# A change to a kernel

A Trainium2 kernel in raw Bass. Each change is traced through the code before it is run; then its result is given, and at the end why.

## The inputs

From the reference program:

~~~python
D_MODEL = 1024
BATCH = 1
SEQ = 512
DEPTH = 1
D_INNER = 2 * D_MODEL
D_ATTN = D_INNER // 2
D_SSM = D_INNER - D_ATTN
SB_HEAD_DIM = 64
SB_HEADS = D_ATTN // SB_HEAD_DIM
SSM_HEAD_DIM = 64
SSM_HEADS = D_SSM // SSM_HEAD_DIM
SSM_GROUPS = 2
SSM_STATE = 128
CONV_WIDTH = 4
SSD_CHUNK = 128
Q_BLOCK = 128
NORM_EPS = 1e-6
D_XBC = D_SSM + 2 * SSM_GROUPS * SSM_STATE
D_PROJ = 4 * D_ATTN + D_XBC + SSM_HEADS + D_SSM
DT_MIN = 1e-3
DT_MAX = 1e-1
DEPTH_2 = 2
N_MIXERS = 2
RWKV_HEAD = 64
RWKV_HEADS = D_MODEL // RWKV_HEAD
DECAY_LORA = 64
AAA_LORA = 64
MV_LORA = 32
GATE_LORA = 160
GN_EPS = 64e-5
N_RWKV_BRANCHES = 6
ATT_HEADS = 16
QK_HEAD = 64
V_HEAD = 64
Q_LORA = 256
KV_LORA = 128
IDX_HEADS = 8
IDX_DIM = 64
TOPK_MAX = 256
DSA_IN = Q_LORA + KV_LORA + IDX_DIM + IDX_HEADS
REL_BUCKETS = 32
REL_MAX_DIST = 128
D_FF = 2816
CONV_W = 3
DN_ALPHA = (2 * DEPTH_2) ** 0.25
DN_BETA = (8 * DEPTH_2) ** -0.25
LN_EPS = 1e-5
_drawn_inputs = setup_inputs
def setup_inputs(seed=0):
    out = dict(first_inputs(seed))
    for name, value in second_inputs(seed + 1).items():
        if name != "x":
            out[name + "_2"] = value
    return out
def setup_inputs(seed=0):
    import zlib
    import numpy as np
    out = dict(_drawn_inputs(seed))
    spreads = {}
    factors = {'conv_b': 6.389,
     'd_skip': 3.56,
     'rwkv_w1_2': 4.648,
     'rwkv_w2_2': 4.692,
     'rwkv_a0_2': 5.624,
     'rwkv_k_k_2': 8.0,
     'rwkv_k_a_2': 4.902,
     'rwkv_lnx_g_2': 8.0,
     'rwkv_lnx_b_2': 8.0,
     'dsa_q_norm_g_2': 8.0,
     'dsa_kv_norm_g_2': 8.0,
     'dsa_kidx_g_2': 8.0,
     'dsa_kidx_b_2': 8.0,
     'ffn_conv_b_2': 6.081}
    for name, (base, spread) in spreads.items():
        noise = np.random.default_rng([zlib.crc32(name.encode()), seed]).standard_normal(out[name].shape)
        drawn = base * np.exp(spread * noise) if base else spread * noise
        out[name] = jnp.asarray(drawn.astype(out[name].dtype))
    for name, factor in factors.items():
        out[name] = (out[name] * factor).astype(out[name].dtype)
    return out
~~~

## The kernel

This version passes the check below. Parts that the changes do not touch are left out, as marked.

~~~python
import numpy as np
import concourse.bass as bass
from concourse import mybir
from contextlib import ExitStack
P = 128
T = 512
D = 1024
KT = D // P
NB = T // P
HD = 64
H = D // HD
D_SSM = 1024
# ... lines 13 to 21 left out
C0 = float(np.exp(-0.5))
BAND = T + P
# ... lines 24 to 75 left out
def program(nc, A, out, stop=None, dump=None):
# ... lines 77 to 85 left out
    def sem(name):
        section.append(nc.alloc_semaphore(name))
        return section[-1]
# ... lines 89 to 92 left out
    with ctx:
        F = [sb(f"act{i}", [P, KT, T]) for i in range(5)]
# ... lines 95 to 97 left out
        small = sb("small", [P, 256])
        mod = sb("mod", [P, 24])
        stat = sb("stat", [P, 2, T])
# ... lines 101 to 117 left out
        PS = ctx.enter_context(nc.psum_tensor("banks", [P, 8, T], f32))
        late = sb("late", [P, SB_N])
        aux = sb("aux", [P, 3584])
        ctx.callback(give_up, 0)
        restore("first")
        def col(name, i):
            return cols[:, COL_AT[name] + i:COL_AT[name] + i + 1]
        def mat(name):
            return squares[:, MAT_AT[name] * P:MAT_AT[name] * P + P]
# ... lines 127 to 129 left out
        def planned(array, n_tiles, k_tiles, n_cols=P):
# ... lines 131 to 158 left out
        weight_used = nc.alloc_semaphore("weight_used")
        stored = nc.alloc_semaphore("out_stored")
        at = {"issued": 0, "used": 0, "ahead": 0}
        def next_chunk(pe):
            i = at["used"]
            pe.wait_ge(weight_loaded[i % RING], 16 * (i // RING + 1))
            at["used"] += 1
            at["ahead"] = max(0, at["ahead"] - 1)
            return ring[:, i % RING, :]
# ... lines 168 to 170 left out
                def _(pe):
                    for p in programs:
                        p["tensor"](pe)
                @block.vector
                def _(dve):
                    for p in programs:
                        p["vector"](dve)
                @block.scalar
                def _(act):
                    for p in programs:
                        p["scalar"](act)
                @block.sync
                def _(sp):
                    stream(sp)
        def gemm_program(name, n_tiles, k_tiles, rhs, evac, n_cols=P, prepare=None, rhs_ready=None):
            per = -(-k_tiles // 8)
            first = at["used"] + at["ahead"]
            at["ahead"] += per * n_tiles
            names = list(evac)
            taken = {e: sem(name + "_taken_by_" + e) for e in names}
            who = lambda n: names[n % len(names)]
            nth = lambda n: n // len(names) + 1
            prepared = sem(name + "_prepared") if prepare else None
# ... lines 194 to 216 left out
            def vector(dve):
                if prepare:
                    for k in range(k_tiles):
                        prepare(k).then_inc(prepared, 1)
                if "dve" in evac:
                    run("dve", dve)
            return {"tensor": tensor, "vector": vector, "scalar": scalar}
        def gemm(*args, **kw):
            run_stage(gemm_program(*args, **kw))
        def split_program(name, k_tiles, rhs, evac, prepare=None, rhs_ready=None):
            x_high, x_low, w_high, w_low = open_split(name, 7, 2)
            first = at["used"] + at["ahead"]
            at["ahead"] += k_tiles
            (e, take), = evac.items()
            xh_made, xl_made, wh_made, wl_made, prepared, complete = (
# ... lines 232 to 280 left out
        def split_chain(name, *jobs):
            x_high, x_low, w_high, w_low = open_split(name, 7, 2)
            first = at["used"] + at["ahead"]
            steps = [(job, k) for job in jobs for k in range(job["k_tiles"])]
            begins = [sum(job["k_tiles"] for job in jobs[:g]) for g in range(len(jobs) + 1)]
            at["ahead"] += len(steps)
            xh_made, xl_made, wh_made, wl_made, prepared, complete, taken = (
# ... lines 288 to 295 left out
                    last = k == job["k_tiles"] - 1
# ... lines 297 to 312 left out
            def take_all(eng, g):
                for n in range(8):
# ... lines 315 to 318 left out
                    jobs[g]["take"](eng, n, PS[:, n, :]).then_inc(taken, 1)
            def scalar(act):
                for s, (job, k) in enumerate(steps):
                    i = first + s
                    act.wait_ge(weight_loaded[i % RING], 16 * (i // RING + 1))
                    if s >= 2:
                        act.wait_ge(weight_used, i - 1)
                    nc.scalar.copy(w_high[:, s % 2, :], ring[:, i % RING, :]).then_inc(wh_made, 1)
                    if job.get("prepare"):
                        act.wait_ge(prepared, n_prepared[s])
                    if job.get("ready"):
                        job["ready"](act, k)
                    nc.scalar.copy(x_high[:, s % 2, :], job["rhs"](k)).then_inc(xh_made, 1)
                    for g in range(len(jobs) - 1):
                        if s == begins[g + 1] and jobs[g]["by"] == "act":
                            take_all(act, g)
                if jobs[-1]["by"] == "act":
                    take_all(act, len(jobs) - 1)
            def vector(dve):
                def prepare(s):
                    if s < len(steps) and steps[s][0].get("prepare"):
                        if s >= 8:
                            dve.wait_ge(xh_made, s - 7)
                            dve.wait_ge(xl_made, s - 7)
                        steps[s][0]["prepare"](steps[s][1]).then_inc(prepared, 1)
                prepare(0)
                for s, (job, k) in enumerate(steps):
                    prepare(s + 1)
                    dve.wait_ge(wh_made, s + 1)
                    nc.vector.tensor_tensor(w_low[:, s % 2, :], ring[:, (first + s) % RING, :], w_high[:, s % 2, :].bitcast(f32), ALU.subtract).then_inc(wl_made, 1)
                    dve.wait_ge(xh_made, s + 1)
                    nc.vector.tensor_tensor(x_low[:, s % 2, :], job["rhs"](k), x_high[:, s % 2, :].bitcast(f32), ALU.subtract).then_inc(xl_made, 1)
                    for g in range(len(jobs) - 1):
                        if s == begins[g + 1] and jobs[g]["by"] == "dve":
# ... lines 353 to 359 stand in the diff
        def stream(sp):
            while at["issued"] < min(len(plan), at["used"] + RING):
                i = at["issued"]
                src, w = plan[i]
                if i >= RING:
                    sp.wait_ge(weight_used, i - RING + 1)
                sp.dma_start(ring[:, i % RING, 0:w], src).then_inc(weight_loaded[i % RING], 16)
                at["issued"] += 1
        def norm_program(name, x, n_tiles, n_channels, eps, gain, write, centered=False, bias=None, scratch=None, turn=0):
            summed, squared, eps_set, fixed = sem(name + "_summed"), sem(name + "_squared"), sem(name + "_eps_set"), sem(name + "_fixed")
            centred, rooted, scaled, shifted = sem(name + "_centred"), sem(name + "_rooted"), sem(name + "_scaled"), sem(name + "_shifted")
            sq = scratch
            means, squares_sum, root, eps_col = PS[:, 4 + 2 * turn, :], PS[:, 5 + 2 * turn, :], stat[:, turn, :], small[:, 250 + turn:251 + turn]
            sums = 1 if centered else 0
            def tensor(pe):
                if centered:
                    for i in range(n_tiles):
                        mm = nc.tensor.matmul(means, mat("ones"), x(i), start=i == 0, stop=i == n_tiles - 1)
                    mm.then_inc(summed, 1)
                for i in range(n_tiles):
                    pe.wait_ge(squared, i + 1)
                    mm = nc.tensor.matmul(squares_sum, mat("ones"), sq(i), start=i == 0, stop=i == n_tiles - 1)
                mm.then_inc(summed, 1)
            def scalar(act):
                for i in range(n_tiles):
                    if centered:
                        act.wait_ge(centred, i + 1)
                    nc.scalar.activation(sq(i), x(i), ACT.Square, scale=n_channels ** -0.5).then_inc(squared, 1)
                act.wait_ge(eps_set, 1)
                act.wait_ge(summed, sums + 1)
                nc.scalar.activation(root, squares_sum, ACT.Abs_reciprocal_sqrt, bias=eps_col).then_inc(rooted, 1)
                if bias is not None:
                    for i in range(n_tiles):
                        act.wait_ge(scaled, i + 1)
# ... lines 394 to 420 left out
        def loads(name, pairs):
            loaded = sem(name)
            with nc.Block() as block:
                @block.scalar
                def _(act):
                    for dst, src in pairs:
                        act.dma_start(dst, src).then_inc(loaded, 16)
                    act.wait_ge(loaded, 16 * len(pairs))
                @block.sync
                def _(sp):
                    stream(sp)
        def copy_act(dst):
            return lambda eng, n, bank: nc.scalar.copy(dst(n), bank)
# ... lines 434 to 442 left out
                    def _(sp):
                        sp.dma_start(dump, ap).then_inc(w, 16)
                        for i in range(RING):
                            sp.wait_ge(weight_loaded[i], 16 * len(range(i, at["issued"], RING)))
                        sp.wait_ge(w, 16)
                raise Stop
        def rows(t):
            return lambda i: t[:, i, :]
# ... lines 451 to 455 left out
        squared, summed, rooted, fixed, eps_set = (sem("norm_in_" + n) for n in ("squared", "summed", "rooted", "fixed", "eps_set"))
        scaled, shifted = sem("norm_in_scaled"), sem("norm_in_shifted")
        root, fix, eps_col, sq = stat[:, 0, :], stat[:, 1, :], small[:, 250:251], F[3]
# ... lines 459 to 702 left out
            def _(sp):
                stream(sp)
        restore("after_sb")
        checkpoint("o", o[:, :, :])
        def conv_program(name, n_tiles, rhs, taps, w_col, b_col, dst, pair_out=None, split=None):
            first = at["used"] + at["ahead"]
            at["ahead"] += n_tiles
# ... lines 710 to 785 left out
                def _(dve):
                    nc.vector.tensor_tensor(dst, a, b, ALU.mult)
                @block.sync
                def _(sp):
                    stream(sp)
# ... lines 791 to 800 left out
        flat = lambda t: t[:, :, :].rearrange("p a b -> p (a b)")
# ... lines 802 to 810 left out
            def _(pe):
                w = next_chunk(pe)
                for b in range(NB):
                    for k in range(8):
                        mm = nc.tensor.matmul(PS[:, 0, b * H:(b + 1) * H], h[:, k, b * P:(b + 1) * P], w[:, k * H:(k + 1) * H], start=k == 0, stop=k == 7)
                mm.then_inc(weight_used, 1)
            @block.scalar
            def _(act):
                nc.scalar.activation(by_block(ea_), over_blocks("a_log"), ACT.Exp).then_inc(dt_act, 1)
                act.wait_ge(dt_step, 2)
                nc.scalar.activation(m_, m_, ACT.Exp).then_inc(dt_act, 1)
                act.wait_ge(dt_act, 2)
                nc.scalar.activation(m_, m_, ACT.Ln, bias=1.0).then_inc(dt_act, 1)
# ... lines 824 to 834 left out
            def _(sp):
                stream(sp)
# ... lines 837 to 847 left out
            def _(dve):
                nc.vector.memset(state, 0.0).then_inc(zeroed, 1)
        for c in range(NB):
            t0, t1 = c * P, (c + 1) * P
            da_c, dt_c = da_[:, c * H:(c + 1) * H], dt_[:, c * H:(c + 1) * H]
            cums, moved, cbs, broad = (sem(f"scan{c}_{n}") for n in ("cums", "moved", "cb", "broadcast"))
            vec, sca, outs, states = (sem(f"scan{c}_{n}") for n in ("vec", "act", "y_ready", "state_ready"))
            with nc.Block() as block:
# ... lines 856 to 928 left out
                def _(pe):
                    for hh in range(H):
                        if hh % 4 == 0:
                            pe.wait_ge(vec, 15 + 2 * (hh // 4))
                        dst = PS[hh % 2 * HD:(hh % 2 + 1) * HD, 1 + hh // 8, hh // 2 % 4 * P:(hh // 2 % 4 + 1) * P]
# ... lines 934 to 947 left out
        run_stage(norm_ssm, split_chain("w_out",
                  dict(k_tiles=16, rhs=lambda k: y_attn[:, k, :] if k < 8 else y_ssm[:, k - 8, :], by="dve",
                       ready=lambda eng, k: y_ssm_ready(eng, k - 8) if k >= 8 else None,
                       take=lambda e, n, b: nc.vector.scalar_tensor_tensor(out=x[:, n, :], in0=b, scalar=mod[:, 16 + n:17 + n], in1=x[:, n, :],
# ... lines 952 to 956 left out
        r, kx, v, xx, xm, a_, sig, tmp = F[1:9]
        ALL = lambda t: t[:, :, :]
        def differences(dst):
            with nc.Block() as block:
                @block.vector
                def _(dve):
                    nc.vector.tensor_tensor(dst[:, :, 1:T], x[:, :, 0:T - 1], x[:, :, 1:T], ALU.subtract)
                    nc.vector.tensor_scalar(dst[:, :, 0:1], x[:, :, 0:1], -1.0, None, ALU.mult)
                @block.sync
                def _(sp):
                    stream(sp)
        def mixed(dst, diff, branch):
            return lambda k: nc.vector.scalar_tensor_tensor(out=dst[:, k, :], in0=diff[:, k, :], scalar=col("mix", branch * 8 + k),
                                                            in1=x[:, k, :], op0=ALU.mult, op1=ALU.add)
        def lora_out(name, parts, evac):
            ready, taken = sem(name + "_ready"), sem(name + "_taken")
            with nc.Block() as block:
                @block.tensor
                def _(pe):
                    for n in range(8):
                        if n >= 4:
                            pe.wait_ge(taken, n - 3)
                        for j, (w, hid) in enumerate(parts):
                            mm = nc.tensor.matmul(PS[:, n % 4, :], w[:, n * P:(n + 1) * P], hid, start=j == 0, stop=j == len(parts) - 1)
                        mm.then_inc(ready, 1)
                def run(eng):
                    for n in range(8):
                        eng.wait_ge(ready, n + 1)
                        evac["act" if "act" in evac else "dve"](eng, n, PS[:, n % 4, :]).then_inc(taken, 1)
                if "act" in evac:
                    @block.scalar
                    def _(act):
                        run(act)
                else:
# ... lines 991 to 1100 stand in the diff
        with_k = [flat(tmp)[:, i * 1024:(i + 1) * 1024] for i in range(4)]
        GT_ = [aux[:, i * T:(i + 1) * T] for i in range(4)]
        G_ = [aux[:, 2048:2560], aux[:, 2560:3072]]
        Q_ = [aux[:, 3072:3584], late[:, 0:T]]
        W_, U_, S_ = late[:, T:2 * T], stat[:, 0, :], stat[:, 1, :]
        names = ["grams", "gram_moved", "start_made", "q_made", "q_moved", "g_made", "g_moved", "gt_moved",
                 "turned", "turned_moved", "w_made", "w_moved", "u_made", "u_moved", "y_made", "y_moved", "s_made", "s_moved"]
        (grams, gram_moved, start_made, q_made, q_moved, g_made, g_moved, gt_moved, turned, turned_moved, w_made, w_moved,
         u_made, u_moved, y_made, y_moved, s_made, s_moved) = (sem("wkv_" + n) for n in names)
        s_zero = sem("wkv_state_zeroed")
        with nc.Block() as block:
            @block.vector
            def _(dve):
                nc.vector.memset(S_, 0.0).then_inc(s_zero, 1)
        HALVES = (slice(0, HD), slice(HD, P))
        by_pair = lambda t: t.rearrange("p (h l) -> p h l", h=8)
        over_pairs = lambda m: m.unsqueeze(1).to_broadcast([P, 8, m.shape[1]])
        pair_cols = lambda p, w=HD: slice(p * w, (p + 1) * w)
        ident64 = mat("ident64")[:, 0:HD]
        first_mask, first_mask_t = mat("first64")[:, 0:HD], mat("first64")[:, HD:P]
# ... lines 1121 to 1125 left out
        with nc.Block() as block:
            @block.tensor
            def _(pe):
                def gram(c, bank, left, rights):
                    n = len(rights)
                    for p in range(8):
                        for j, right in enumerate(rights):
                            for half in HALVES:
                                at0 = p * n + j
                                dst = PS[half, bank + at0 // 8, at0 % 8 * LC:(at0 % 8 + 1) * LC]
# ... lines 1136 to 1251 left out
            def _(dve):
                def take_gram(i, n, x):
# ... lines 1254 to 1262 left out
                    bank, dst = (2 * x, with_b[c % 4]) if n in (1, 3) else (2 * x, with_k[c % 4])
# ... lines 1264 to 1312 left out
            def _(pool):
                for c in range(NCH):
# ... lines 1315 to 1317 left out
                    nc.gpsimd.tensor_tensor(by_pair(G_[x]), by_pair(G_[x]), over_pairs(ident64), ALU.add).then_inc(start_made, 1)
                    pool.wait_ge(gram_moved, 6 * i + 2 * x + 2)
                    nc.gpsimd.tensor_tensor(by_pair(GT_[c % 4]), nt, over_pairs(first_mask_t), ALU.mult).then_inc(start_made, 1)
                    pool.wait_ge(start_made, 3 * c + 2)
                    nc.gpsimd.tensor_tensor(by_pair(GT_[c % 4]), by_pair(GT_[c % 4]), over_pairs(ident64), ALU.add).then_inc(start_made, 1)
            @block.scalar
            def _(act):
                def take_turned(c):
                    for n, t in enumerate((v, kt, bt)):
                        act.wait_ge(turned, 3 * c + n + 1)
                        nc.scalar.copy(tokens(t, c), by_pair(PS[:, 6 + (3 * c + n) % 2, :])).then_inc(turned_moved, 1)
                def take_y(c):
                    act.wait_ge(y_made, c + 1)
                    nc.scalar.copy(tokens(rt, c), by_pair(PS[:, 7, :])).then_inc(y_moved, 1)
                for i in range(NCH // 2 + 1):
                    for c in (2 * i, 2 * i + 1):
                        if c < NCH:
                            take_turned(c)
                    for c in (2 * i - 2, 2 * i - 1):
# ... lines 1337 to 1389 stand in the diff
            i0 = (2 * layer + which) * 8
            return norm_program(f"ln{layer}{which}", rows(x), 8, D, 1e-5, lambda i: col("ln_g", i0 + i), rows(x), centered=True,
                 bias=lambda i: col("ln_b", i0 + i), scratch=rows(F[3]))
        def ffn(layer):
            hid = lambda i: F[1 + i // 8][:, i % 8, :]
            tile_of = lambda n: n // 2 + n % 2 * FT
            ln, ln_ready = layer_norm(layer, 0)
            parts = open_split(f"up{layer}", 5, KT)
            run_stage(ln, conv_program(f"up{layer}", 2 * FT, None, 3,
                      lambda n, j: col("ffn_conv_w", (layer * 3 + j) * 2 * FT + tile_of(n)),
                      lambda n: col("ffn_conv_b", layer * 2 * FT + tile_of(n)),
                      lambda n: F[4][:, n // 2 % 2, :] if n % 2 else hid(n // 2), pair_out=hid, split=(*parts, rows(x), ln_ready)))
            split_gemm(f"down{layer}", FT, hid, {"dve": add_to_x})
        split_gemm("w_o", 8, rows(yy), {"dve": add_to_x})
        ffn(0)
        end_section()
        low = F[1]
        c_q, c_kv, k_idx = rows(low), low[:, 2, :], low[:, 3, :]
        ln, ln_ready = layer_norm(0, 1)
        run_stage(ln, gemm_program("d_in", 4, 8, rows(x), {"act": copy_act(rows(low))}, rhs_ready=ln_ready))
        w_idx = small[:, 144:176]
        w_idx_taken = sem("w_idx_taken")
        first = at["used"]
        with nc.Block() as block:
            @block.tensor
            def _(pe):
                w = next_chunk(pe)
                for b in range(NB):
                    for k in range(8):
                        mm = nc.tensor.matmul(PS[:, 0, b * 8:(b + 1) * 8], x[:, k, b * P:(b + 1) * P], w[:, k * 8:(k + 1) * 8], start=k == 0, stop=k == 7)
                mm.then_inc(weight_used, 1)
            @block.vector
            def _(dve):
                dve.wait_ge(weight_used, first + 1)
                nc.vector.tensor_scalar(w_idx, PS[:, 0, 0:32], 8 ** -0.5 * 64 ** -0.5, None, ALU.mult).then_inc(w_idx_taken, 1)
            @block.sync
            def _(sp):
                stream(sp)
        norm("norm_cq", c_q, 2, 256, 1e-6, lambda i: col("q_norm_g", i), c_q, scratch=rows(F[8]))
        norm("norm_ckv", lambda i: c_kv, 1, P, 1e-6, lambda i: col("kv_norm_g", 0), lambda i: c_kv, scratch=rows(F[8]))
        norm("norm_kidx", lambda i: k_idx, 1, P, 1e-5, lambda i: col("kidx_g", 0), lambda i: k_idx, centered=True,
             bias=lambda i: col("kidx_b", 0), scratch=rows(F[8]))
# ... lines 1432 to 1440 left out
        band_dram = nc.dram_tensor("band", (H, BAND), f32, kind="Internal")
# ... lines 1442 to 1445 left out
        with nc.Block() as block:
            @block.tensor
            def _(pe):
                nc.tensor.matmul(PS[0:16, 0, :], rb, oneh[:, 0:T], start=True, stop=True)
                nc.tensor.matmul(PS[0:16, 1, 0:P], rb, oneh[:, T:BAND], start=True, stop=True).then_inc(band_made, 1)
                for b in range(NB):
                    mm = nc.tensor.transpose(PS[:, 2, b * P:(b + 1) * P], low[:, 2, b * P:(b + 1) * P], mat("ident"))
                mm.then_inc(tok_made, 1)
            @block.scalar
            def _(act):
                act.wait_ge(band_made, 1)
                nc.scalar.copy(band, PS[0:16, 0:2, :].rearrange("p a b -> p (a b)")[:, 0:BAND]).then_inc(band_taken, 1)
                act.wait_ge(tok_made, 1)
                nc.scalar.copy(ckv_tok, PS[:, 2, :]).then_inc(tok_taken, 1)
            @block.sync
            def _(sp):
                sp.wait_ge(band_taken, 1)
                sp.dma_start(band_dram.ap(), band).then_inc(band_stored, 16)
                sp.wait_ge(band_stored, 16)
                for i in range(2):
                    src = bass.AP(band_dram, i * 8 * BAND, [[1, P], [BAND, 8], [1, T]])
                    sp.dma_start(toep[i][:, :, :], src).then_inc(toep_loaded, 16)
                stream(sp)
# ... lines 1469 to 1522 left out
            def _(sp):
                sp.wait_ge(toep_loaded, 32)
        LG_BANK = [(2, 0), (3, 0), (2, P), (4, 0)]
# ... lines 1526 to 1535 left out
        with nc.Block() as block:
            @block.tensor
            def _(pe):
# ... lines 1539 to 1545 left out
                def logits(hh):
# ... lines 1547 to 1549 left out
                    for b in range(NB):
                        n = (b + 1) * P
                        bank, at0 = LG_BANK[b]
# ... lines 1553 to 1653 left out
            def _(sp):
                sp.dma_start(out, ALL(x)).then_inc(stored, 16)
                sp.wait_ge(stored, 16)
def weight_tiles(w, n_cols=P):
# ... lines 1658 to 1678 left out
    at = D_XBC0 = 4096 + 1536
# ... lines 1680 to 1711 left out
~~~

## The check

Each version is built for the chip and then run in the instruction-level simulator with its race detector on. The run must end, and the outputs must be finite and agree with the reference within bounds. A version can fail by a data race, a semaphore race, a deadlock, NaN or inf, wrong values, a read of memory that it has not written, or a refusal by the build. The simulator fills memory that was never written with NaN and refuses most reads of bytes that still belong to an earlier tile.

## Change 1, to the kernel above

~~~diff
--- before.py
+++ after.py
@@ -353,7 +353,9 @@
                             take_all(dve, g)
                 if jobs[-1]["by"] == "dve":
                     take_all(dve, len(jobs) - 1)
-            return {"tensor": tensor, "vector": vector, "scalar": scalar}
+            return {"tensor": tensor, "vector": vector, "scalar": scalar,
+                    "inputs_split": lambda eng: eng.wait_ge(xh_made, len(steps)),
+                    "bank_free": lambda eng, n: eng.wait_ge(taken, 8 * (len(jobs) - 1) + n + 1)}
         def split_gemm(name, *args, **kw):
             run_stage(split_program(name, *args, **kw))
             restore(name)
@@ -991,110 +993,157 @@
                     @block.vector
                     def _(dve):
                         run(dve)
-        differences(xx)
-        run_stage(split_chain("rkv", *(dict(k_tiles=8, rhs=rows(xm), by="act", take=copy_act(rows(dst)), prepare=mixed(xm, xx, b))
-                                       for b, dst in enumerate((r, kx, v)))))
+        def nothing(eng):
+            pass
+        def subtract_previous(dst):
+            def vector(dve):
+                nc.vector.tensor_tensor(dst[:, :, 1:T], x[:, :, 0:T - 1], x[:, :, 1:T], ALU.subtract)
+                nc.vector.tensor_scalar(dst[:, :, 0:1], x[:, :, 0:1], -1.0, None, ALU.mult)
+            return {"tensor": nothing, "vector": vector, "scalar": nothing}
+        of_heads, to_heads = aux[:, 1024:1024 + KT * H], aux[0:H, 0:D]
+        sums16 = aux[0:H, 1280:1280 + T]
+        w2_, a2_ = aux[0:HD, 2048:3072], aux[HD:P, 2048:3072]
+        hid_w, hid_a = aux[0:HD, 3072:3584], aux[HD:P, 3072:3584]
+        lora_in, mix_w, mix_a, hid_made, hid_taken = sem("lora_in"), sem("mix_w"), sem("mix_a"), sem("hid_made"), sem("hid_taken")
+        def fetch_lora(act):
+            for dst, src in ((w2_, A["w_w2"]), (a2_, A["w_a2"]), (of_heads, A["of_heads"]), (to_heads, A["to_heads"])):
+                act.dma_start(dst, src).then_inc(lora_in, 16)
+        def hidden_tensor(pe):
+            chain["bank_free"](pe, 0)
+            w, a = next_chunk(pe), next_chunk(pe)
+            for k in range(8):
+                pe.wait_ge(mix_w, k + 1)
+                mm_w = nc.tensor.matmul(PS[0:HD, 0, :], w[:, k * HD:(k + 1) * HD], a_[:, k, :], start=k == 0, stop=k == 7, skip_group_check=True)
+                pe.wait_ge(mix_a, k + 1)
+                mm_a = nc.tensor.matmul(PS[HD:P, 0, :], a[:, k * HD:(k + 1) * HD], xm[:, k, :], start=k == 0, stop=k == 7, skip_group_check=True)
+            mm_w.then_inc(weight_used, 1)
+            mm_a.then_inc(weight_used, 1)
+        def hidden_vector(dve):
+            chain["inputs_split"](dve)
+            for k in range(8):
+                mixed(a_, xx, 3)(k).then_inc(mix_w, 1)
+                mixed(xm, xx, 4)(k).then_inc(mix_a, 1)
+        def hidden_scalar(act):
+            act.wait_ge(weight_used, first_hidden + 2)
+            nc.scalar.activation(hid_w, PS[0:HD, 0, :], ACT.Tanh).then_inc(hid_taken, 1)
+            nc.scalar.copy(hid_a, PS[HD:P, 0, :]).then_inc(hid_taken, 1)
+            act.wait_ge(lora_in, 64)
+        chain = split_chain("rkv", *(dict(k_tiles=8, rhs=rows(xm), by="act", take=copy_act(rows(dst)), prepare=mixed(xm, xx, b))
+                                     for b, dst in enumerate((r, kx, v))))
+        first_hidden = at["used"] + at["ahead"]
+        at["ahead"] += 2
+        a_ = F[6]
+        run_stage(subtract_previous(xx), {"tensor": nothing, "vector": nothing, "scalar": fetch_lora}, chain,
+                  {"tensor": hidden_tensor, "vector": hidden_vector, "scalar": hidden_scalar})
         restore("rkv")
         a_, sig, tmp = F[6:9]
-        lw = flat(tmp)
-        w2_, a2_, hid_w, hid_a = lw[0:64, 0:D], lw[0:64, D:2 * D], lw[0:64, 2 * D:2 * D + T], lw[0:64, 2 * D + T:3 * D]
-        loads("lora_loaded", [(w2_, A["w_w2"]), (a2_, A["w_a2"])])
-        gemm("lora_w", 1, 8, rows(xm), {"act": lambda e, n, b: nc.scalar.activation(hid_w, b, ACT.Tanh)}, n_cols=64, prepare=mixed(xm, xx, 3))
-        lora_out("decay", [(w2_, hid_w)], {"act": lambda e, n, b: nc.scalar.activation(sig[:, n, :], b, ACT.Sigmoid, bias=col("w0", n))})
-        gemm("lora_a", 1, 8, rows(xm), {"act": copy_act(lambda n: hid_a)}, n_cols=64, prepare=mixed(xm, xx, 4))
-        lora_out("rate", [(a2_, hid_a)], {"act": lambda e, n, b: nc.scalar.activation(a_[:, n, :], b, ACT.Sigmoid, bias=col("a0", n))})
         kk, bonus = xm, xx
-        e1, e2, e3 = sem("kk_vec"), sem("kk_act"), sem("kk_sums")
-        of_heads, to_heads = aux[:, 1024:1024 + KT * H], aux[0:H, 0:D]
-        sums16 = aux[0:H, 1280:1280 + T]
-        loads("selectors_loaded", [(of_heads, A["of_heads"]), (to_heads, A["to_heads"])])
-        with nc.Block() as block:
-            @block.vector
-            def _(dve):
-                for i in range(8):
-                    nc.vector.tensor_scalar(kk[:, i, :], kx[:, i, :], col("k_k", i), None, ALU.mult).then_inc(e1, 1)
-                dve.wait_ge(e2, 9)
-                nc.vector.tensor_scalar(sums16, sums16, 1e-12, None, ALU.max).then_inc(e1, 1)
-                dve.wait_ge(e1, 9)
-                nc.vector.reciprocal(sums16, sums16).then_inc(e1, 1)
-                dve.wait_ge(e3, 2)
-                nc.vector.tensor_tensor(ALL(kk), ALL(kk), PS[:, :, :], ALU.mult).then_inc(e1, 1)
-                dve.wait_ge(e1, 11)
-                for i in range(8):
-                    nc.vector.tensor_scalar(tmp[:, i, :], a_[:, i, :], 1.0, col("k_a", i), ALU.subtract, ALU.mult).then_inc(e1, 1)
-                dve.wait_ge(e1, 19)
-                nc.vector.scalar_tensor_tensor(out=ALL(kx), in0=ALL(tmp), scalar=1.0, in1=ALL(kx), op0=ALU.add, op1=ALU.mult).then_inc(e1, 1)
-                dve.wait_ge(e1, 20)
-                for i in range(8):
-                    nc.vector.scalar_tensor_tensor(out=tmp[:, i, :], in0=r[:, i, :], scalar=col("r_k", i), in1=kx[:, i, :],
-                                                   op0=ALU.mult, op1=ALU.mult).then_inc(e1, 1)
-                dve.wait_ge(e3, 3)
-                nc.vector.tensor_tensor(ALL(bonus), PS[:, :, :], ALL(v), ALU.mult).then_inc(e1, 1)
-            @block.scalar
-            def _(act):
-                for i in range(8):
-                    act.wait_ge(e1, i + 1)
-                    nc.scalar.activation(tmp[:, i, :], kk[:, i, :], ACT.Square).then_inc(e2, 1)
-                act.wait_ge(e3, 1)
-                nc.scalar.activation(sums16, PS[0:H, 0, :], ACT.Sqrt).then_inc(e2, 1)
-            @block.tensor
-            def _(pe):
-                for i in range(8):
-                    pe.wait_ge(e2, i + 1)
-                    mm = nc.tensor.matmul(PS[0:H, 0, :], of_heads[:, i * H:(i + 1) * H], tmp[:, i, :], start=i == 0, stop=i == 7)
-                mm.then_inc(e3, 1)
-                pe.wait_ge(e1, 10)
-                for i in range(8):
-                    mm = nc.tensor.matmul(PS[:, i, :], to_heads[:, i * P:(i + 1) * P], sums16, start=True, stop=True)
-                mm.then_inc(e3, 1)
-                pe.wait_ge(e1, 11)
-                for i in range(8):
-                    pe.wait_ge(e1, 21 + i)
-                    mm = nc.tensor.matmul(PS[:, i, :], mat("head_ones"), tmp[:, i, :], start=True, stop=True)
-                mm.then_inc(e3, 1)
         LC, NCH = 64, 8
         ch = lambda t: t[:, :, :].rearrange("p a (c l) -> p (a c) l", c=NCH)
         mid, e_mid, e_end, fac = (late[:, 1024 + 64 * i:1088 + 64 * i] for i in range(4))
-        s1, s2 = sem("decay_vec"), sem("decay_act")
+        e_start, restart = small[:, 16:80], stat[:, 0, :]
+        rate_made, sig_taken, a_taken, keyed, key_sq = sem("rate_made"), sem("sig_taken"), sem("a_taken"), sem("keyed"), sem("key_squared")
+        key_sums, rooted, inverted, spread, key_unit = sem("key_sums"), sem("key_rooted"), sem("key_inverted"), sem("key_spread"), sem("key_unit")
+        restarted, summed, centred, gain_less, k_scaled = sem("restarted"), sem("log_summed"), sem("log_centred"), sem("gain_less"), sem("k_scaled")
+        rk_made, rk_sums, bonus_made = sem("rk_made"), sem("rk_sums"), sem("bonus_made")
+        decayed, grown, ends, start_grown, b_made = sem("decayed"), sem("grown"), sem("chunk_ends"), sem("start_grown"), sem("b_made")
+        prepared = sem("wkv_inputs")
         with nc.Block() as block:
+            @block.tensor
+            def _(pe):
+                for n in range(8):
+                    if n >= 3:
+                        pe.wait_ge(sig_taken, n - 2)
+                        pe.wait_ge(a_taken, n - 2)
+                    bank = 2 + 2 * (n % 3)
+                    nc.tensor.matmul(PS[:, bank, :], w2_[:, n * P:(n + 1) * P], hid_w, start=True, stop=True)
+                    nc.tensor.matmul(PS[:, bank + 1, :], a2_[:, n * P:(n + 1) * P], hid_a, start=True, stop=True).then_inc(rate_made, 1)
+                for n in range(8):
+                    pe.wait_ge(key_sq, n + 1)
+                    mm = nc.tensor.matmul(PS[0:H, 0, :], of_heads[:, n * H:(n + 1) * H], bonus[:, n, :], start=n == 0, stop=n == 7)
+                mm.then_inc(key_sums, 1)
+                pe.wait_ge(inverted, 2)
+                pe.wait_ge(sig_taken, 8)
+                pe.wait_ge(a_taken, 8)
+                for n in range(8):
+                    nc.tensor.matmul(PS[:, n, :], to_heads[:, n * P:(n + 1) * P], sums16, start=True, stop=True).then_inc(spread, 1)
+                for n in range(8):
+                    pe.wait_ge(rk_made, n + 1)
+                    pe.wait_ge(key_unit, n + 1)
+                    nc.tensor.matmul(PS[:, n, :], mat("head_ones"), bonus[:, n, :], start=True, stop=True).then_inc(rk_sums, 1)
+            @block.scalar
+            def _(act):
+                for n in range(8):
+                    bank = 2 + 2 * (n % 3)
+                    act.wait_ge(keyed, n + 1)
+                    nc.scalar.activation(bonus[:, n, :], kk[:, n, :], ACT.Square).then_inc(key_sq, 1)
+                    act.wait_ge(rate_made, n + 1)
+                    nc.scalar.activation(sig[:, n, :], PS[:, bank, :], ACT.Sigmoid, bias=col("w0", n)).then_inc(sig_taken, 1)
+                    nc.scalar.activation(a_[:, n, :], PS[:, bank + 1, :], ACT.Sigmoid, bias=col("a0", n)).then_inc(a_taken, 1)
+                act.wait_ge(key_sums, 1)
+                nc.scalar.activation(sums16, PS[0:H, 0, :], ACT.Sqrt).then_inc(rooted, 1)
+                act.wait_ge(centred, 2)
+                nc.scalar.activation(e_start, mid, ACT.Exp, scale=C0).then_inc(start_grown, 1)
+                nc.scalar.activation(ALL(sig), ALL(tmp), ACT.Exp, scale=-C0).then_inc(decayed, 1)
+                act.wait_ge(decayed, 1)
+                act.wait_ge(ends, 1)
+                nc.scalar.activation(ALL(tmp), ALL(tmp), ACT.Exp, scale=C0).then_inc(grown, 1)
+                nc.scalar.activation(e_mid, mid, ACT.Exp, scale=-C0).then_inc(grown, 1)
             @block.vector
             def _(dve):
-                restart = stat[:, 0, :]
-                nc.vector.memset(restart, 1.0).then_inc(s1, 1)
-                dve.wait_ge(s1, 1)
-                nc.vector.memset(restart.rearrange("p (c l) -> p c l", c=NCH)[:, :, 0:1], 0.0).then_inc(s1, 1)
-                dve.wait_ge(s1, 2)
-                for i in range(8):
-                    nc.vector.tensor_tensor_scan(tmp[:, i, :], restart, sig[:, i, :], 0.0, ALU.mult, ALU.add).then_inc(s1, 1)
-                dve.wait_ge(s1, 10)
-                nc.vector.tensor_copy(mid.unsqueeze(2), ch(tmp)[:, :, LC // 2 - 1:LC // 2]).then_inc(s1, 1)
-                dve.wait_ge(s1, 11)
-                nc.vector.tensor_tensor(ch(tmp), ch(tmp), mid.unsqueeze(2).to_broadcast([P, 64, LC]), ALU.subtract).then_inc(s1, 1)
-                dve.wait_ge(s1, 12)
-                nc.vector.tensor_tensor(ALL(sig), ALL(tmp), ALL(sig), ALU.subtract).then_inc(s1, 1)
-                nc.vector.tensor_tensor(ALL(a_), ALL(a_), ALL(kk), ALU.mult).then_inc(s1, 1)
-                dve.wait_ge(s1, 14)
-                dve.wait_ge(s2, 1)
-                nc.vector.scalar_tensor_tensor(out=ALL(kk), in0=ALL(sig), scalar=-1.0, in1=ALL(kk), op0=ALU.mult, op1=ALU.mult).then_inc(s1, 1)
-                dve.wait_ge(s2, 2)
-                nc.vector.tensor_tensor(ALL(a_), ALL(a_), ALL(sig), ALU.mult).then_inc(s1, 1)
-                nc.vector.tensor_tensor(ALL(kx), ALL(kx), ALL(sig), ALU.mult).then_inc(s1, 1)
-                dve.wait_ge(s2, 3)
-                nc.vector.tensor_tensor(ALL(r), ALL(r), ALL(tmp), ALU.mult).then_inc(s1, 1)
-                nc.vector.tensor_copy(e_end.unsqueeze(2), ch(tmp)[:, :, LC - 1:LC]).then_inc(s1, 1)
-                dve.wait_ge(s1, 19)
-                dve.wait_ge(s2, 4)
+                for n in range(8):
+                    nc.vector.tensor_scalar(kk[:, n, :], kx[:, n, :], col("k_k", n), None, ALU.mult).then_inc(keyed, 1)
+                nc.vector.memset(restart, 1.0).then_inc(restarted, 1)
+                dve.wait_ge(restarted, 1)
+                nc.vector.memset(restart.rearrange("p (c l) -> p c l", c=NCH)[:, :, 0:1], 0.0).then_inc(restarted, 1)
+                dve.wait_ge(restarted, 2)
+                for n in range(8):
+                    dve.wait_ge(sig_taken, n + 1)
+                    nc.vector.tensor_tensor_scan(tmp[:, n, :], restart, sig[:, n, :], 0.0, ALU.mult, ALU.add).then_inc(summed, 1)
+                dve.wait_ge(summed, 8)
+                nc.vector.tensor_copy(mid.unsqueeze(2), ch(tmp)[:, :, LC // 2 - 1:LC // 2]).then_inc(centred, 1)
+                dve.wait_ge(centred, 1)
+                nc.vector.tensor_tensor(ch(tmp), ch(tmp), mid.unsqueeze(2).to_broadcast([P, 64, LC]), ALU.subtract).then_inc(centred, 1)
+                dve.wait_ge(rooted, 1)
+                nc.vector.tensor_scalar(sums16, sums16, 1e-12, None, ALU.max).then_inc(inverted, 1)
+                dve.wait_ge(inverted, 1)
+                nc.vector.reciprocal(sums16, sums16).then_inc(inverted, 1)
+                for n in range(8):
+                    dve.wait_ge(spread, n + 1)
+                    nc.vector.tensor_tensor(kk[:, n, :], kk[:, n, :], PS[:, n, :], ALU.mult).then_inc(key_unit, 1)
+                    dve.wait_ge(gain_less, n + 1)
+                    nc.vector.scalar_tensor_tensor(out=kx[:, n, :], in0=bonus[:, n, :], scalar=1.0, in1=kx[:, n, :], op0=ALU.add, op1=ALU.mult).then_inc(k_scaled, 1)
+                dve.wait_ge(key_unit, 8)
+                nc.vector.tensor_tensor(ALL(a_), ALL(a_), ALL(kk), ALU.mult).then_inc(b_made, 1)
+                dve.wait_ge(decayed, 1)
+                nc.vector.tensor_copy(e_end.unsqueeze(2), ch(sig)[:, :, LC - 1:LC]).then_inc(ends, 1)
+                dve.wait_ge(b_made, 1)
+                nc.vector.scalar_tensor_tensor(out=ch(kk)[:, :, 1:LC], in0=ch(sig)[:, :, 0:LC - 1], scalar=-1.0, in1=ch(kk)[:, :, 1:LC],
+                                               op0=ALU.mult, op1=ALU.mult).then_inc(prepared, 1)
+                dve.wait_ge(start_grown, 1)
+                nc.vector.scalar_tensor_tensor(out=ch(kk)[:, :, 0:1], in0=e_start.unsqueeze(2), scalar=-1.0, in1=ch(kk)[:, :, 0:1],
+                                               op0=ALU.mult, op1=ALU.mult).then_inc(prepared, 1)
+                dve.wait_ge(grown, 1)
+                nc.vector.tensor_tensor(ALL(a_), ALL(a_), ALL(tmp), ALU.mult).then_inc(prepared, 1)
+                dve.wait_ge(rk_made, 8)
+                nc.vector.tensor_tensor(ALL(kx), ALL(kx), ALL(tmp), ALU.mult).then_inc(prepared, 1)
+                nc.vector.tensor_tensor(ALL(r), ALL(r), ALL(sig), ALU.mult).then_inc(prepared, 1)
+                for n in range(8):
+                    dve.wait_ge(rk_sums, n + 1)
+                    nc.vector.tensor_tensor(bonus[:, n, :], PS[:, n, :], v[:, n, :], ALU.mult).then_inc(bonus_made, 1)
+                dve.wait_ge(grown, 2)
                 by_c = lambda t: t.rearrange("p (a c) -> p a c", c=NCH)
-                nc.vector.tensor_tensor(by_c(fac)[:, :, 0:NCH - 1], by_c(e_end)[:, :, 0:NCH - 1], by_c(e_mid)[:, :, 1:NCH], ALU.mult).then_inc(s1, 1)
-            @block.scalar
-            def _(act):
-                act.wait_ge(s1, 13)
-                nc.scalar.activation(ALL(sig), ALL(sig), ACT.Exp, scale=-C0).then_inc(s2, 1)
-                act.wait_ge(s1, 15)
-                nc.scalar.activation(ALL(sig), ALL(tmp), ACT.Exp, scale=C0).then_inc(s2, 1)
-                act.wait_ge(s2, 2)
-                nc.scalar.activation(ALL(tmp), ALL(tmp), ACT.Exp, scale=-C0).then_inc(s2, 1)
-                nc.scalar.activation(e_mid, mid, ACT.Exp, scale=-C0).then_inc(s2, 1)
+                nc.vector.tensor_tensor(by_c(fac)[:, :, 0:NCH - 1], by_c(e_end)[:, :, 0:NCH - 1], by_c(e_mid)[:, :, 1:NCH], ALU.mult).then_inc(prepared, 1)
+            @block.gpsimd
+            def _(pool):
+                pool.wait_ge(key_sums, 1)
+                for n in range(8):
+                    pool.wait_ge(a_taken, n + 1)
+                    nc.gpsimd.tensor_scalar(bonus[:, n, :], a_[:, n, :], 1.0, col("k_a", n), ALU.subtract, ALU.mult).then_inc(gain_less, 1)
+                for n in range(8):
+                    pool.wait_ge(k_scaled, n + 1)
+                    nc.gpsimd.scalar_tensor_tensor(out=bonus[:, n, :], in0=r[:, n, :], scalar=col("r_k", n), in1=kx[:, n, :],
+                                                   op0=ALU.mult, op1=ALU.mult).then_inc(rk_made, 1)
         rt, kt, at_, bt = r, kx, kk, a_
         LEVELS = 5
         with_b = [flat(sig)[:, i * 1024:(i + 1) * 1024] for i in range(4)]
@@ -1337,53 +1386,101 @@
                         if c >= 0:
                             take_y(c)
         checkpoint("wkv", ALL(r))
-        yy, sq = r, tmp
-        n1, n2, n3 = sem("gn_vec"), sem("gn_act"), sem("gn_sums")
-        loads("selectors_loaded_again", [(of_heads, A["of_heads"]), (to_heads, A["to_heads"])])
+        yy, sq, diff, mix_g = r, tmp, F[2], F[3]
+        g2_ = [flat(F[5])[0:80, i * D:(i + 1) * D] for i in range(2)]
+        hid_g = [flat(F[5])[0:80, 2 * D + i * T:2 * D + (i + 1) * T] for i in range(2)]
+        gate = F[6]
+        heads_in, g2_in, mean_made, gn_centred, gn_squared, gn_sums = (sem("gn_" + n) for n in ("heads_in", "g2_in", "mean", "centred", "squared", "sums"))
+        gn_rooted, gn_inverted, gn_spread, gn_scaled, gn_shifted, gn_eps = (sem("gn_" + n) for n in ("rooted", "inverted", "spread", "scaled", "shifted", "eps"))
+        differed, mixed_g, hid_g_taken, gate_out, gate_moved, gated = (sem("gate7_" + n) for n in ("differed", "mixed", "hid_taken", "out", "moved", "done"))
+        first_g = at["used"]
         with nc.Block() as block:
             @block.tensor
             def _(pe):
-                for i in range(8):
-                    mm = nc.tensor.matmul(PS[:, i, :], mat("head_ones"), yy[:, i, :], start=True, stop=True).then_inc(n3, 1)
-                for i in range(8):
-                    pe.wait_ge(n2, i + 1)
-                    mm = nc.tensor.matmul(PS[0:H, 0, :], of_heads[:, i * H:(i + 1) * H], sq[:, i, :], start=i == 0, stop=i == 7)
-                mm.then_inc(n3, 1)
-                pe.wait_ge(n1, 10)
-                for i in range(8):
-                    nc.tensor.matmul(PS[:, i, :], to_heads[:, i * P:(i + 1) * P], sums16, start=True, stop=True).then_inc(n3, 1)
+                for n in range(8):
+                    nc.tensor.matmul(PS[:, n, :], mat("head_ones"), yy[:, n, :], start=True, stop=True).then_inc(mean_made, 1)
+                pe.wait_ge(gn_centred, 8)
+                g = next_chunk(pe), next_chunk(pe)
+                for k in range(8):
+                    pe.wait_ge(mixed_g, k + 1)
+                    for n in range(2):
+                        mm = nc.tensor.matmul(PS[0:80, 1 + n, :], g[n][:, k * 80:(k + 1) * 80], mix_g[:, k, :], start=k == 0, stop=k == 7)
+                        if k == 7:
+                            mm.then_inc(weight_used, 1)
+                pe.wait_ge(heads_in, 32)
+                for n in range(8):
+                    pe.wait_ge(gn_squared, n + 1)
+                    mm = nc.tensor.matmul(PS[0:H, 0, :], of_heads[:, n * H:(n + 1) * H], sq[:, n, :], start=n == 0, stop=n == 7)
+                mm.then_inc(gn_sums, 1)
+                pe.wait_ge(hid_g_taken, 2)
+                pe.wait_ge(g2_in, 32)
+                def gate_tile(n):
+                    if n >= 4:
+                        pe.wait_ge(gate_moved, n - 3)
+                    for j in range(2):
+                        mm = nc.tensor.matmul(PS[:, 3 + n % 4, :], g2_[j][:, n * P:(n + 1) * P], hid_g[j], start=j == 0, stop=j == 1)
+                    mm.then_inc(gate_out, 1)
+                for n in range(4):
+                    gate_tile(n)
+                pe.wait_ge(gn_inverted, 1)
+                for n in range(8):
+                    if n >= 4:
+                        pe.wait_ge(gn_scaled, n - 3)
+                    nc.tensor.matmul(PS[:, (0, 1, 2, 7)[n % 4], :], to_heads[:, n * P:(n + 1) * P], sums16, start=True, stop=True).then_inc(gn_spread, 1)
+                    if n % 2:
+                        gate_tile(4 + n // 2)
             @block.vector
             def _(dve):
-                for i in range(8):
-                    dve.wait_ge(n3, i + 1)
-                    nc.vector.scalar_tensor_tensor(out=yy[:, i, :], in0=PS[:, i, :], scalar=-1.0 / HD, in1=yy[:, i, :],
-                                                   op0=ALU.mult, op1=ALU.add).then_inc(n1, 1)
-                nc.vector.memset(small[:, 250:251], 64e-5).then_inc(n1, 1)
-                dve.wait_ge(n2, 9)
-                nc.vector.reciprocal(sums16, sums16).then_inc(n1, 1)
-                for i in range(8):
-                    dve.wait_ge(n3, 10 + i)
-                    nc.vector.scalar_tensor_tensor(out=yy[:, i, :], in0=yy[:, i, :], scalar=col("lnx_g", i), in1=PS[:, i, :],
-                                                   op0=ALU.mult, op1=ALU.mult).then_inc(n1, 1)
-                    dve.wait_ge(n1, 11 + 2 * i)
-                    nc.vector.scalar_tensor_tensor(out=yy[:, i, :], in0=yy[:, i, :], scalar=col("lnx_b", i), in1=bonus[:, i, :],
-                                                   op0=ALU.add, op1=ALU.add).then_inc(n1, 1)
+                nc.vector.memset(small[:, 250:251], 64e-5).then_inc(gn_eps, 1)
+                nc.vector.tensor_tensor(diff[:, :, 1:T], x[:, :, 0:T - 1], x[:, :, 1:T], ALU.subtract).then_inc(differed, 1)
+                nc.vector.tensor_scalar(diff[:, :, 0:1], x[:, :, 0:1], -1.0, None, ALU.mult).then_inc(differed, 1)
+                for n in range(8):
+                    dve.wait_ge(mean_made, n + 1)
+                    nc.vector.scalar_tensor_tensor(out=yy[:, n, :], in0=PS[:, n, :], scalar=-1.0 / HD, in1=yy[:, n, :],
+                                                   op0=ALU.mult, op1=ALU.add).then_inc(gn_centred, 1)
+                dve.wait_ge(differed, 2)
+                for k in range(8):
+                    mixed(mix_g, diff, 5)(k).then_inc(mixed_g, 1)
+                dve.wait_ge(gn_rooted, 1)
+                nc.vector.reciprocal(sums16, sums16).then_inc(gn_inverted, 1)
+                for n in range(8):
+                    dve.wait_ge(gn_spread, n + 1)
+                    nc.vector.scalar_tensor_tensor(out=yy[:, n, :], in0=yy[:, n, :], scalar=col("lnx_g", n), in1=PS[:, (0, 1, 2, 7)[n % 4], :],
+                                                   op0=ALU.mult, op1=ALU.mult).then_inc(gn_scaled, 1)
+                    if n >= 2:
+                        dve.wait_ge(gn_shifted, n - 1)
+                        dve.wait_ge(gate_moved, n - 1)
+                        nc.vector.tensor_tensor(yy[:, n - 2, :], yy[:, n - 2, :], gate[:, n - 2, :], ALU.mult).then_inc(gated, 1)
+                for n in range(6, 8):
+                    dve.wait_ge(gn_shifted, n + 1)
+                    dve.wait_ge(gate_moved, n + 1)
+                    nc.vector.tensor_tensor(yy[:, n, :], yy[:, n, :], gate[:, n, :], ALU.mult).then_inc(gated, 1)
+            @block.gpsimd
+            def _(pool):
+                for n in range(8):
+                    pool.wait_ge(gn_scaled, n + 1)
+                    nc.gpsimd.scalar_tensor_tensor(out=yy[:, n, :], in0=yy[:, n, :], scalar=col("lnx_b", n), in1=bonus[:, n, :],
+                                                   op0=ALU.add, op1=ALU.add).then_inc(gn_shifted, 1)
             @block.scalar
             def _(act):
-                for i in range(8):
-                    act.wait_ge(n1, i + 1)
-                    nc.scalar.activation(sq[:, i, :], yy[:, i, :], ACT.Square, scale=HD ** -0.5).then_inc(n2, 1)
-                act.wait_ge(n1, 9)
-                act.wait_ge(n3, 9)
-                nc.scalar.activation(sums16, PS[0:H, 0, :], ACT.Sqrt, bias=small[0:H, 250:251]).then_inc(n2, 1)
-        differences(F[2])
-        g2_ = [flat(F[4])[0:80, i * D:(i + 1) * D] for i in range(2)]
-        hid_g = [flat(F[4])[0:80, 2 * D + i * T:2 * D + (i + 1) * T] for i in range(2)]
-        loads("g2_loaded", [(g2_[0], A["w_g2"][0:80, :]), (g2_[1], A["w_g2"][80:160, :])])
-        gemm("lora_g", 2, 8, rows(F[3]), {"act": lambda e, n, b: nc.scalar.activation(hid_g[n], b, ACT.Sigmoid)}, n_cols=80,
-             prepare=mixed(F[3], F[2], 5))
-        lora_out("gate7", [(g2_[0], hid_g[0]), (g2_[1], hid_g[1])],
-                 {"dve": lambda e, n, b: nc.vector.tensor_tensor(yy[:, n, :], yy[:, n, :], b, ALU.mult)})
+                for dst, src, landed in ((of_heads, A["of_heads"], heads_in), (to_heads, A["to_heads"], heads_in),
+                                         (g2_[0], A["w_g2"][0:80, :], g2_in), (g2_[1], A["w_g2"][80:160, :], g2_in)):
+                    act.dma_start(dst, src).then_inc(landed, 16)
+                for n in range(8):
+                    act.wait_ge(gn_centred, n + 1)
+                    nc.scalar.activation(sq[:, n, :], yy[:, n, :], ACT.Square, scale=HD ** -0.5).then_inc(gn_squared, 1)
+                act.wait_ge(weight_used, first_g + 2)
+                for n in range(2):
+                    nc.scalar.activation(hid_g[n], PS[0:80, 1 + n, :], ACT.Sigmoid).then_inc(hid_g_taken, 1)
+                act.wait_ge(gn_eps, 1)
+                act.wait_ge(gn_sums, 1)
+                nc.scalar.activation(sums16, PS[0:H, 0, :], ACT.Sqrt, bias=small[0:H, 250:251]).then_inc(gn_rooted, 1)
+                for n in range(8):
+                    act.wait_ge(gate_out, n + 1)
+                    nc.scalar.copy(gate[:, n, :], PS[:, 3 + n % 4, :]).then_inc(gate_moved, 1)
+            @block.sync
+            def _(sp):
+                stream(sp)
         def add_to_x(e, n, b):
             return nc.vector.scalar_tensor_tensor(out=x[:, n, :], in0=x[:, n, :], scalar=ALPHA, in1=b, op0=ALU.mult, op1=ALU.add)
         def layer_norm(layer, which):
~~~

### Trace

1. Hunks in order.
 - `split_chain` returns two extra entries: `inputs_split` waits `xh_made >= len(steps)`, and `bank_free(n)` waits `taken >= 8*(jobs-1)+n+1`.
 - The rkv section: `differences`, two lora `gemm`s and two `lora_out`s become one `run_stage` of four programs. It uses PS bank 0 in two partition halves, `aux` 1024 to 3584, and F[6] (`a_`) and F[1..8] aliases.
 - The kk, bonus and decay blocks become one block with about 20 semaphores, gpsimd work, `small[:,16:80]`, `stat[:,0]` and PS banks 0 to 7.
 - The group norm and gate become one block using F[2], F[3], F[5], F[6], PS banks 0 to 7 and ring chunks.

2. Names. `r, kx, v, xx, xm, a_, sig, tmp = F[1:9]` gives r=F1, kx=F2, v=F3, xx=F4, xm=F5, a_=F6, sig=F7, tmp=F8. `open_split(name, 7, 2)` seems to take its split buffers from F[7] on; its body is left out, and `restore("rkv")` follows the stage. `a_ = F[6]` is set again before the stage and `a_, sig, tmp = F[6:9]` after it. `F` is created with 5 entries, and `F[8]` is used in the passing code, so extension lies in left-out lines. F[6] may be released by a split that opens at 7; index 7 leaves F[6] whole.

3. Keys of a program: `run_stage` reads `p["tensor"]`, `p["vector"]`, `p["scalar"]`; extra keys are harmless. Closures `hidden_tensor` and `hidden_scalar` use `chain` and `first_hidden`, bound before `run_stage`. `a_` is read late as F[6]. Fine.

4. Chunk order. `first = used + ahead` in the chain, then `ahead += 24`; `first_hidden = used+ahead`, then `ahead += 2`. `next_chunk` decrements `ahead` by one per use; the chain's tensor, mostly left out, presumably calls `next_chunk` per step. The plan must hold w then a after the 24 rkv chunks; formerly lora_w came first, then lora_a, one chunk each (`per = 1`). Same order. Width 64 columns times 8 is 512, indexed `k*HD`, matching the gemm's n_cols=64 layout.

5. Chunk release. `weight_used` is counted per chunk in order. `mm_w.then_inc` and `mm_a.then_inc` give two. Activation waits `first_hidden + 2`. `stream` issues only up to `used + RING`; it runs when the sync block is traced, after tensor, so all issues are covered: plan up to used+RING. Does the sync queue wait for `weight_used >= i-RING+1`? With all 26 used in the stage these come in order. At step s the chain's scalar waits `weight_used >= i-1` for buffers. Fine.

6. `hidden_tensor`: `bank_free(pe,0)` waits taken >= 17, meaning the v job's bank 0 is copied. The later banks 1 to 7 may still be read by act; hidden writes bank 0 only. Act program order: `take_all` of job 2 on act, then hidden_scalar. Act copies bank 0 then the others; no collision with bank 0. Is `taken` incremented only in `take_all` in order by one engine? Yes, by="act" for all. Good.

7. The two accumulating groups in bank 0: `PS[0:HD]` and `PS[HD:P]`, partitions 0-63 and 64-127, disjoint quadrants. The Trainium skill's PSUM page says groups in different quadrants of one bank are independent. Output base 64 with M=64 is column tile 64. Both use K=128 rows, one row group. Legal.

8. `hidden_vector`: waits `xh_made >= 24`, then writes `a_` and xm. xm is also read by DVE itself for x_low (last `tensor_tensor` reads `job["rhs"](k)`), same engine, in order; a write after a read on one queue. The chain's prepare wrote xm with a wait `xl_made >= s-7` before rewriting, which suggests that the author ordered WAR on the same engine. Here in hidden_vector only xh_made is waited, and the x_low subtracts of steps 16 to 23 read xm on DVE. Would the race detector flag same-engine WAR? Elsewhere in the passing code: `differences` writes have none. In the decay code, `tensor_tensor(ALL(sig), ...)` then next DVE op without wait: old line `tensor_tensor(ALL(sig), ALL(tmp), ALL(sig))` followed by reads only. In old kk code, `dve.wait_ge(e1, 20)` precedes tmp writes that follow a DVE read of tmp by the same engine, but kx RAW needs it anyway. In `norm` similar. Old decay: `tensor_tensor(ALL(a_)...,kk)` reads kk, then writing kk waits `s1,14`, which includes that reader; ambiguous. The VectorE page describes a pipeline drain after each op, but does not say that it makes a write after a read safe. Left open. a_ = F[6] is written while unused by the chain.

9. `subtract_previous(xx)`: writes xx without semaphore, and then in the same block the chain's DVE `prepare(0)` reads xx (`mixed(xm, xx, b)` reads `diff[:, 0, :]`) immediately. Previously `differences` was its own block, whose end is a barrier. Is that a same-engine RAW with no wait? The writes: first `tensor_tensor(dst[:, :, 1:T])` over all k, then the `tensor_scalar(dst[:, :, 0:1])`. Then `prepare(0)`, with s=0, has no waits (`if s >= 8`), and issues `scalar_tensor_tensor` reading `xx[:,0,:]`, including column 0 just written by the preceding op. Between run_stage programs, `def _(dve): for p in programs: p["vector"](dve)` inserts nothing. fetch_lora's vector is `nothing`. The second access follows immediately.

10. Does the machine order it? The Trainium skill's VectorE page states that the DRAIN does not make a same-engine read-after-write safe: consecutive DVE ops with no semaphore read stale data, and one intervening op removes it. In other places the kernel waits between dependent DVE instructions: `dve.wait_ge(restarted, 1)` between two memsets, `dve.wait_ge(inverted, 1)`, `dve.wait_ge(differed, 2)` in the new gate block before `mixed(mix_g, diff, 5)`. The last one guards exactly this pattern. In the rkv stage no counterpart exists, as `subtract_previous` increments nothing. In the removed version the block boundary closed it.

11. Could a left-out line close it? `run_stage` lines 168 to 170 are omitted, but the vector function is printed whole: a loop over programs. `prepare` inside the chain's vector is printed whole. No wait there.

12. Remaining places, briefly. `hidden_vector` reads xx written long before; no issue after ordering. The rate block: bank `2+2*(n%3)` covers 2 to 7; key sums in bank 0; n=3 waits sig_taken 1 and a_taken 1. Spread into banks 0..7 waits inverted 2, hence rooted. Bonus: act Square of `keyed`, gpsimd waits key_sums before overwriting bonus. Pool's second loop overwrites bonus after k_scaled. `rk_sums` writes bank n after key_unit n+1. Closed.

13. `sums16` at aux[0:16,1280:1792], `to_heads` aux[0:16,0:1024], `of_heads` 1024:1152, w2 2048:3072, hid 3072:3584; disjoint. `a2_` and `hid_a` both start at partition 64, as a matmul requires. `e_start` in small 16:80: written by act, read after start_grown. The `kk` column 0 write and columns 1: are disjoint. `tmp` exp waits ends and decayed; grown.

14. Gate block: means in banks 0 to 7, then after gn_centred 8 hidden in banks 1, 2 and the gn_sums group in bank 0; gate tiles 3..6; spread banks 0,1,2,7: bank 0 after gn_inverted, banks 1, 2 after hid_g_taken 2. `sums16` DVE reciprocal after rooted. Act copies of gate bank follow. Gate in F[6] over kk/a_, finished. Closed.

15. Weighing: the riskiest place is the unguarded write of xx by `subtract_previous` followed by `prepare(0)` on the same engine. It is certain on every run, and the race detector should name it first. The WAR of step 8 is second and doubtful. The forecast is a data race.

Verdict before the run: it fails with a data race (chance of passing: 14 in 100).

### Result

The version was refused by the build.

~~~text
ValueError: I-6449: Engine Pool is invalid for TensorScalarPtr instruction. Must be DVE. A scalar_tensor_tensor runs only on the Vector engine (DVE), and the compiler refuses the program. Use nc.vector.scalar_tensor_tensor
  line 1805, in kernel: program(nc, dram, out)
  line 1137, in program: @block.gpsimd
  line 1145, in _: nc.gpsimd.scalar_tensor_tensor(out=bonus[:, n, :], in0=r[:, n, :], scalar=col("r_k", n), in1=kx[:, n, :],
~~~

## Trying a fix

The message refuses Engine Pool for TensorScalarPtr: line 1145, in the block opened at 1137, issues `nc.gpsimd.scalar_tensor_tensor` for `bonus`. The change's `gn_shifted` line has the same slip. The first Pool loop's `tensor_scalar` was traced before it without complaint. As one `scalar_tensor_tensor`, the operation must come from DVE, with waits for its own `k_scaled` and `gn_scaled` results; one DVE instruction replaces one Pool instruction, so the counts of `rk_made` and `gn_shifted` stay. The build stopped before any run, so the unguarded `xx` that steps 9 and 10 found is still there: `prepare(0)` follows `subtract_previous` with no wait. A two-count semaphore supplies it. Step 8's rewrite of `xm` gets the wait on `xl_made` that the chain's own `prepare` uses.

~~~diff
--- before.py
+++ after.py
@@ -355,5 +355,5 @@
                     take_all(dve, len(jobs) - 1)
             return {"tensor": tensor, "vector": vector, "scalar": scalar,
-                    "inputs_split": lambda eng: eng.wait_ge(xh_made, len(steps)),
+                    "inputs_split": lambda eng: (eng.wait_ge(xh_made, len(steps)), eng.wait_ge(xl_made, len(steps))),
                     "bank_free": lambda eng, n: eng.wait_ge(taken, 8 * (len(jobs) - 1) + n + 1)}
         def split_gemm(name, *args, **kw):
@@ -997,7 +997,9 @@
             pass
         def subtract_previous(dst):
+            subtracted = sem("previous_subtracted")
             def vector(dve):
-                nc.vector.tensor_tensor(dst[:, :, 1:T], x[:, :, 0:T - 1], x[:, :, 1:T], ALU.subtract)
-                nc.vector.tensor_scalar(dst[:, :, 0:1], x[:, :, 0:1], -1.0, None, ALU.mult)
+                nc.vector.tensor_tensor(dst[:, :, 1:T], x[:, :, 0:T - 1], x[:, :, 1:T], ALU.subtract).then_inc(subtracted, 1)
+                nc.vector.tensor_scalar(dst[:, :, 0:1], x[:, :, 0:1], -1.0, None, ALU.mult).then_inc(subtracted, 1)
+                dve.wait_ge(subtracted, 2)
             return {"tensor": nothing, "vector": vector, "scalar": nothing}
         of_heads, to_heads = aux[:, 1024:1024 + KT * H], aux[0:H, 0:D]
@@ -1114,4 +1116,8 @@
                     dve.wait_ge(gain_less, n + 1)
                     nc.vector.scalar_tensor_tensor(out=kx[:, n, :], in0=bonus[:, n, :], scalar=1.0, in1=kx[:, n, :], op0=ALU.add, op1=ALU.mult).then_inc(k_scaled, 1)
+                for n in range(8):
+                    dve.wait_ge(k_scaled, n + 1)
+                    nc.vector.scalar_tensor_tensor(out=bonus[:, n, :], in0=r[:, n, :], scalar=col("r_k", n), in1=kx[:, n, :],
+                                                   op0=ALU.mult, op1=ALU.mult).then_inc(rk_made, 1)
                 dve.wait_ge(key_unit, 8)
                 nc.vector.tensor_tensor(ALL(a_), ALL(a_), ALL(kk), ALU.mult).then_inc(b_made, 1)
@@ -1141,8 +1147,4 @@
                     pool.wait_ge(a_taken, n + 1)
                     nc.gpsimd.tensor_scalar(bonus[:, n, :], a_[:, n, :], 1.0, col("k_a", n), ALU.subtract, ALU.mult).then_inc(gain_less, 1)
-                for n in range(8):
-                    pool.wait_ge(k_scaled, n + 1)
-                    nc.gpsimd.scalar_tensor_tensor(out=bonus[:, n, :], in0=r[:, n, :], scalar=col("r_k", n), in1=kx[:, n, :],
-                                                   op0=ALU.mult, op1=ALU.mult).then_inc(rk_made, 1)
         rt, kt, at_, bt = r, kx, kk, a_
         LEVELS = 5
@@ -1448,4 +1450,7 @@
                     nc.vector.scalar_tensor_tensor(out=yy[:, n, :], in0=yy[:, n, :], scalar=col("lnx_g", n), in1=PS[:, (0, 1, 2, 7)[n % 4], :],
                                                    op0=ALU.mult, op1=ALU.mult).then_inc(gn_scaled, 1)
+                    dve.wait_ge(gn_scaled, n + 1)
+                    nc.vector.scalar_tensor_tensor(out=yy[:, n, :], in0=yy[:, n, :], scalar=col("lnx_b", n), in1=bonus[:, n, :],
+                                                   op0=ALU.add, op1=ALU.add).then_inc(gn_shifted, 1)
                     if n >= 2:
                         dve.wait_ge(gn_shifted, n - 1)
@@ -1456,10 +1461,4 @@
                     dve.wait_ge(gate_moved, n + 1)
                     nc.vector.tensor_tensor(yy[:, n, :], yy[:, n, :], gate[:, n, :], ALU.mult).then_inc(gated, 1)
-            @block.gpsimd
-            def _(pool):
-                for n in range(8):
-                    pool.wait_ge(gn_scaled, n + 1)
-                    nc.gpsimd.scalar_tensor_tensor(out=yy[:, n, :], in0=yy[:, n, :], scalar=col("lnx_b", n), in1=bonus[:, n, :],
-                                                   op0=ALU.add, op1=ALU.add).then_inc(gn_shifted, 1)
             @block.scalar
             def _(act):
~~~

No printed Pool `scalar_tensor_tensor` remains. Each moved operation waits for a DVE result already issued, so it adds no cycle, and the waiters on `rk_made` and `gn_shifted` see the old counts. The new semaphore reaches 2 before `prepare(0)`. The risk lies in what the refusal hid: `aux`, bank reuse, the number of semaphores and the left-out buffers of `open_split`. The printed order closes the first two, so a pass is more likely than not. Chance of passing: 68 in 100.

The patched version passed the check.

The pass confirms that the program builds with both `scalar_tensor_tensor` calls on DVE and agrees with the reference in the simulator; it was not run on a chip. The patch cures the fault; both operations are back on DVE, as before the change, and the group-norm block has no Pool body. The `subtracted` wait and the `xl_made` wait were not tested alone, so the run proves neither necessary.

## Why change 1 failed

An engine accepts only its own instruction forms, and the build applies that rule before anything runs. It comes from the message. Before the change both operations were issued through `nc.vector`, in the old kk and group-norm blocks.

A second rule concerns `xx`, though no run reported that fault: by the Trainium skill's VectorE page, a result read by the next DVE instruction with no wait can be stale. Before the change, the end of the block in `differences` stood between write and read.

On a chip. The build refuses this version, so no program exists and nothing reaches a chip.

The trace in hindsight. Step 12 went wrong: "Pool's second loop overwrites bonus after k_scaled" and "Closed" checked only ordering and never whether Pool may issue that instruction. Step 14 closed the gate block without looking at its Pool body, and step 1 left gpsimd out of that hunk.

Step 1 also put the two `lora_out`s into the `run_stage`; their matmuls, with `w2_` and `a2_`, stand in the rate block, and the stage loads `to_heads` into `aux` columns 0 to 1024 as well. Step 14 placed `gate` over kk/a_, but F[6] is `a_` alone; `kk` is `xm`, F[5], which `g2_` and `hid_g` overwrite. None of these slips bears on the refusal.

The printed kernel gave a warning: the visible arithmetic in its Pool body is `nc.gpsimd.tensor_tensor`, while every printed `scalar_tensor_tensor` is on `nc.vector`. That does not prove a ban, and parts of the kernel are left out, but among the printed lines it marks an instruction form new to that engine.

Step 15 called a data race certain and expected it to be reported first, though a refusal by the build precedes any simulated run. The hazard of steps 9 and 10 is supported by the VectorE page, and the patched version closes it with `dve.wait_ge(subtracted, 2)`. Whether the race detector would have reported it was not run.

To carry over. When a change moves an instruction to another engine, check first that this engine accepts that instruction: `scalar_tensor_tensor` is Vector only, while `tensor_tensor` and `tensor_scalar` on Pool were accepted here.
